# A change to a kernel

A Trainium2 kernel in raw Bass. Each change is traced through the code before it is run; then its result is given, and at the end why.

## The inputs

From the reference program:

~~~python
D_MODEL = 1024
BATCH = 1
SEQ = 256
DEPTH = 1
N_MIXERS = 2
N_ATTN_LAYERS = (DEPTH + N_MIXERS - 1) // N_MIXERS
N_FOURIER_LAYERS = DEPTH // N_MIXERS
N_DIFF_HEADS = 8
DIFF_HEAD_DIM = D_MODEL // N_DIFF_HEADS // 2
DIFF_V_DIM = 2 * DIFF_HEAD_DIM
Q_BLOCK = 128
N_FOURIER_GROUPS = 4
FOURIER_GROUP_DIM = D_MODEL // N_FOURIER_GROUPS
N_EXPERT_GROUPS = 4
EXPERTS_PER_GROUP = 4
N_EXPERTS = N_EXPERT_GROUPS * EXPERTS_PER_GROUP
EXPERT_TOP_K = 2
D_EXPERT = D_MODEL // 2
N_ADA = 6
ADA_INIT_SCALE = 0.5
EPS = 1e-6
N_ATTN_HEADS = 8
ATTN_HEAD_DIM = 64
KV_LATENT = 256
N_IDX_HEADS = 8
IDX_HEAD_DIM = 32
TOPK_MAX = 256
N_RWKV_HEADS = 8
RWKV_HEAD_DIM = 64
DECAY_LORA = 64
AAA_LORA = 64
GATE_LORA = 160
N_GROUPS = 4
EXPERTS_PER_GROUP_2 = 8
N_EXPERTS_2 = N_GROUPS * EXPERTS_PER_GROUP_2
D_EXPERT_2 = 512
TOP_K_EXPERTS = 2
NORM_EPS = 1e-6
GN_EPS = 64e-5
ATTN_W = N_ATTN_HEADS * ATTN_HEAD_DIM
RWKV_W = N_RWKV_HEADS * RWKV_HEAD_DIM
IDX_Q_W = N_IDX_HEADS * IDX_HEAD_DIM
def setup_inputs(seed=0):
    out = dict(first_inputs(seed))
    for name, value in second_inputs(seed + 1).items():
        if name != "x":
            out[name + "_2"] = value
    return out
def setup_inputs(seed=0):
    import zlib
    import numpy as np
    out = dict(_drawn_inputs(seed))
    spreads = {}
    factors = {'norm_mix': 6.666,
     'norm_ffn': 4.158,
     'attn_lam_q1': 3.155,
     'attn_lam_k1': 102.712,
     'attn_lam_q2': 6.639,
     'attn_lam_k2': 8.0,
     'attn_subln': 4.716,
     'router_group_b': 8.0,
     'router_expert_b': 7.964,
     'mix_norm_g_2': 4.313,
     'kv_norm_g_2': 28.621,
     'q_norm_g_2': 30.375,
     'k_norm_g_2': 32.938,
     'rwkv_w2_2': 5.41,
     'rwkv_a0_2': 7.459,
     'rwkv_k_k_2': 200.0,
     'rwkv_k_a_2': 8.0,
     'rwkv_ln_w_2': 200.0,
     'rwkv_ln_b_2': 197.439,
     'moe_norm_g_2': 14.388,
     'router_expert_bias_2': 32.474,
     'rwkv_w0_2': 2.686}
    for name, (base, spread) in spreads.items():
        noise = np.random.default_rng([zlib.crc32(name.encode()), seed]).standard_normal(out[name].shape)
        drawn = base * np.exp(spread * noise) if base else spread * noise
        out[name] = __import__('jax').numpy.asarray(drawn.astype(out[name].dtype))
    for name, factor in factors.items():
        out[name] = (out[name] * factor).astype(out[name].dtype)
    return out
~~~

## The kernel

This version passes the check below. Parts that the changes do not touch are left out, as marked.

~~~python
import math
from contextlib import ExitStack
import numpy as np
import concourse.bass as bass
from concourse import mybir
F32 = mybir.dt.float32
I32 = mybir.dt.int32
ALU = mybir.AluOpType
ACT = mybir.ActivationFunctionType
X = mybir.AxisListType.X
P = 128
S = 256
D = 1024
NT = S // P
KC = D // P
EPS = 1e-6
CELL = 4096
# ... lines 18 to 32 left out
def build(nc, inp, out, debug=None, until=99):
    ctx = ExitStack()
    with ctx:
        def sb(name, cols, dt=F32, parts=P):
            return ctx.enter_context(nc.sbuf_tensor(name, [parts, cols], dt))
        sems = {}
        def sem(name):
# ... lines 40 to 46 stand in the diff
                "p2_loaded1", "p2_loaded2", "p2_loaded3", "branch_loaded0", "branch_loaded1", "out_loaded0"}
        def give_back():
            old = sorted(n for n in sems if n not in KEPT)
            nc.clear_and_free_semaphores([sems.pop(n) for n in old])
# ... lines 51 to 58 left out
        v_step = chain(nc.vector, "v_chain")
        p_step = chain(nc.gpsimd, "p_chain")
# ... lines 61 to 63 left out
        tmp = sb("tmp", CELL)
        x_sb = sb("x_sb", NT * D)
        xn_sb = sb("xn_sb", NT * D)
# ... lines 67 to 69 left out
        ones = sb("ones", P)
        before = sb("before", P)
# ... lines 72 to 87 left out
        x3 = x_sb[:, :].rearrange("p (t d) -> p t d", t=NT)
        xn3 = xn_sb[:, :].rearrange("p (t d) -> p t d", t=NT)
        hT = hT_sb[:, :].rearrange("p (c s) -> p c s", c=KC)
        g_b = gate_rows[:, :].rearrange("p (g d) -> p g d", g=2)
# ... lines 92 to 99 left out
        rowsA = tmp[:, 0:P]
        rowsB = tmp[:, P:2 * P]
        rowsC = tmp[0:16, 2 * P:3 * P]
# ... lines 103 to 105 left out
            return colsB[:, stB[name] + i:stB[name] + i + n]
        lam_in = tmp[:, 512:768].rearrange("p (v d) -> p v d", v=4)
        lam = small[:, 0:8]
        AW = 256
# ... lines 110 to 115 stand in the diff
                                                                        CELL + (i - 4) // 2 * 2 * CELL + (i % 2 + 1) * 2048]
            else:
                a = side[:, ada_turn(i) * 2048:(ada_turn(i) + 1) * 2048]
            return a.rearrange("p (c n) -> p c n", c=8)
        def ada_turn(i):
            return i if i < FIRST_ADA else (i - FIRST_ADA) % 3
        def ada_earlier(i):
            return 0 if i < FIRST_ADA else 1 + (i - FIRST_ADA) // 3
        def load_ada(sp, pieces_):
            for i in pieces_:
                if ada_earlier(i):
                    sp.wait_ge(sem(f"ada_used{ada_turn(i)}"), ada_earlier(i))
                sp.dma_start(side_slot(i), w_cols(inp["ada_w"][0], i * AW, (i + 1) * AW)).then_inc(
                    sem(f"ada_loaded{ada_turn(i)}"), 16)
        def ada_ready(eng, i):
            eng.wait_ge(sem(f"ada_loaded{ada_turn(i)}"), 16 * (ada_earlier(i) + 1))
        ada_count = [0]
        def ada_op(v, i, k):
# ... lines 134 to 145 left out
            else:
                ins.then_inc(sem(f"ada_used{ada_turn(i)}"), 1)
# ... lines 148 to 171 left out
        def ada_wait(eng, n):
            last = {}
            for i in range(n):
                last[ada_turn(i)] = ada_earlier(i) + 1
            for slot, uses in last.items():
                eng.wait_ge(sem(f"ada_used{slot}"), uses)
        def ada_product(pe, i, bank):
            ada_ready(pe, i)
            for j in range(2):
                for k in range(KC):
                    last = pe.matmul(ps[bank][:, 2 * i + j:2 * i + j + 1], side_slot(i)[:, k, j * P:(j + 1) * P],
                                     cond[:, k:k + 1], start=(k == 0), stop=(k == KC - 1))
            last.then_inc(sem(f"ada_used{ada_turn(i)}"), 1)
        def ada_columns(pe, vecs, bank, name, chunks=None):
            for n, m in enumerate(vecs):
                for j in range(KC):
                    if chunks is None or n * KC + j in chunks:
                        last = pe.matmul(ps[bank][:, n * KC + j:n * KC + j + 1], acc[:, m * D + j * P:m * D + (j + 1) * P],
                                         ones[:, 0:1], start=True, stop=True)
            last.then_inc(sem(name), 1)
# ... lines 192 to 199 left out
        def rms_scalar(act, n, scr, ready):
            for t in range(NT):
                act.wait_ge(sem(ready[0]), ready[1 + t])
                act.activation(scr[:, t * D:(t + 1) * D], x3[:, t, :], ACT.Square,
                               accum_out=small[:, 8 + t:9 + t]).then_inc(sem("ssq"), 1)
            act.wait_ge(sem("ms_done"), n + 1)
            act.activation(small[:, 12:14], small[:, 10:12], ACT.Sqrt).then_inc(sem("root"), 1)
        def rms_vector(v, n, out3, weight=None, name="xn_ready"):
            v.wait_ge(sem("ssq"), NT * (n + 1))
            v.tensor_scalar(small[:, 10:12], small[:, 8:10], 1.0 / D, EPS, ALU.mult, ALU.add).then_inc(
                sem("ms_done"), 1)
            v.wait_ge(sem("root"), n + 1)
            v_step(v.reciprocal(small[:, 14:16], small[:, 12:14]))
            for t in range(NT):
                if weight is None:
                    ins = v.tensor_scalar(out3[:, t, :], x3[:, t, :], small[:, 14 + t:15 + t], None, ALU.mult)
                else:
                    ins = v.scalar_tensor_tensor(out3[:, t, :], x3[:, t, :], small[:, 14 + t:15 + t], weight,
                                                 ALU.mult, ALU.mult)
            ins.then_inc(sem(name), 1)
        def hT_tensor(pe, n):
            pe.wait_ge(sem("xn_ready"), n + 1)
            for c in range(KC):
                b = ps[4 + c // 2]
                for t in range(NT):
                    o = (c % 2) * S + t * P
                    last = pe.transpose(b[:, o:o + P], xn3[:, t, c * P:(c + 1) * P], ident[:, :])
                if c % 2:
                    last.then_inc(sem("hT_psum"), 1)
# ... lines 229 to 233 left out
        def hT_vector(v, n):
            for c in HT_VECTOR:
                v.wait_ge(sem("hT_psum"), 4 * n + c // 2 + 1)
                dst, src, scale, shift = hT_args(n, c)
                v.tensor_scalar(dst, src, scale, shift, ALU.mult, ALU.add).then_inc(sem("hT_done_v"), 1)
        def hT_scalar(act, n):
            act.wait_ge(sem("modc_ready"), (1, 2, 3, 4)[n])
            for c in HT_SCALAR:
                act.wait_ge(sem("hT_psum"), 4 * n + c // 2 + 1)
                dst, src, scale, shift = hT_args(n, c)
                act.activation(dst, src, ACT.Identity, scale=scale, bias=shift).then_inc(sem("hT_done_a"), 1)
        def hT_wait(eng, n, c=KC - 1):
            eng.wait_ge(sem("hT_done_v"), 4 * n + len([x for x in HT_VECTOR if x <= c]))
# ... lines 247 to 249 left out
        def router_tensor(pe, k, ne):
            pe.wait_ge(sem(f"router{k}"), 64 if k == 0 else 48)
            rw = tmp[:, 2048:2048 + KC * (4 + ne)].rearrange("p (c n) -> p c n", c=KC)
            for c in range(KC):
                hT_wait(pe, 2 * k + 1, c)
                for t in range(NT):
                    last = pe.matmul(ps[t][:, 0:4 + ne], hT[:, c, t * P:(t + 1) * P], rw[:, c, :],
# ... lines 257 to 262 left out
        MOE = [[inp["expert_w_gate"][0], inp["expert_w_up"][0], inp["expert_w_down"][0]],
# ... lines 264 to 266 left out
        def load_expert(sp, k, cells):
            for i in cells:
                sp.dma_start(expert_cell(i), MOE[k][i % 3][i // 3:i // 3 + 1, :, :].rearrange("o (c p) n -> p (o c) n", p=P)).then_inc(
                    sem(f"moe{k}_loaded{i}"), 16)
        with nc.Block() as block:
            @block.sync
            def _(sp):
# ... lines 274 to 277 left out
                sp.dma_start(x3, inp["x"][0].rearrange("(t p) d -> p t d", p=P)).then_inc(sem("x_loaded"), 16)
                load_ada(sp, range(1, 4))
                sp.wait_ge(sem("rows_zero"), 1)
# ... lines 281 to 300 left out
                for i, m in enumerate((2, 5)):
                    sp.dma_start(g_b[:, i, :], inp["ada_b"][0:1, m * D:(m + 1) * D].broadcast_to((P, D))).then_inc(
# ... lines 303 to 305 left out
            def _(pool):
                p_step(pool.memset(ident[:, :], 0.0))
                pool.affine_select(out=ident[:, :], in_=ident[:, :], compare_op=ALU.not_equal, fill=1.0, base=0,
                                   pattern=[[-1, P]], channel_multiplier=1).then_inc(sem("ident"), 1)
                pool.memset(tmp[:, 0:2 * P], 0.0).then_inc(sem("rows_zero"), 1)
                pool.wait_ge(sem("rows_zero"), 1)
                p_step(pool.memset(ones[:, :], 1.0))
                p_step(pool.memset(headones[:, :], 1.0))
                p_step(pool.affine_select(out=before[:, :], in_=ones[:, :], compare_op=ALU.is_gt, fill=0.0, base=0,
                                          pattern=[[1, P]], channel_multiplier=-1))
                p_step(pool.memset(headones[0:64, 64:128], 0.0))
                p_step(pool.memset(headones[64:128, 0:64], 0.0))
                pool.iota(slot_ids[:, :], pattern=[[1, SLOTS]], base=0, channel_multiplier=0,
                          allow_small_or_imprecise_dtypes=True).then_inc(sem("const"), 1)
            @block.tensor
            def _(pe):
                pe.wait_ge(sem("ident"), 1)
                pe.wait_ge(sem("c_loaded"), 32)
# ... lines 324 to 338 stand in the diff
                act.activation(cond[:, :], ps[2][:, 0:16], ACT.Sigmoid).then_inc(sem("sig_c"), 1)
                rms_scalar(act, 0, xn_sb, ("x_loaded", 16, 16))
            @block.vector
            def _(v):
# ... lines 343 to 353 stand in the diff
                v.wait_ge(sem("cols_done"), 2)
        H = 8
        U = H * NT
        qkT = tmp[:, :].rearrange("p (w h s) -> p w h s", w=2, h=H)
        v3 = xn3
# ... lines 359 to 374 left out
        with nc.Block() as block:
            @block.sync
            def _(sp):
                load_ada(sp, range(8, 12))
                load_attn(sp, (1, 3, 5))
                load_ada(sp, range(12, 24))
                sp.wait_ge(sem("v_psum"), H // 2)
                sp.dma_start(cell(4), w_cols(inp["attn_w_out"][0], 0, 512)).then_inc(sem("wo1_loaded0"), 16)
                load_expert(sp, 0, (0, 2))
                sp.wait_ge(sem("v_psum"), H)
                sp.dma_start(cell(5), w_cols(inp["attn_w_out"][0], 512, 1024)).then_inc(sem("wo1_loaded1"), 16)
                load_expert(sp, 0, (1, 3))
                ada_wait(sp, N_ADA_P)
                load_ada2(sp, range(3))
            @block.gpsimd
            def _(pool):
                for t in range(NT):
                    last = pool.iota(dist[t], pattern=[[-1, S]], base=t * P, channel_multiplier=1,
                                     allow_small_or_imprecise_dtypes=True)
                    last.then_inc(sem("dist"), 1)
            @block.tensor
            def _(pe):
# ... lines 397 to 447 left out
                for h in range(H + 1):
# ... lines 449 to 460 left out
                    else:
                        ada_wait(pe, 24)
# ... lines 463 to 473 left out
                    else:
                        ada_rows(pe, 5, 0, "g_psum")
                        ada_columns(pe, (3, 4), 2, "modc_psum")
# ... lines 477 to 479 left out
            def _(act):
# ... lines 481 to 517 left out
                        act.wait_ge(sem("v_psum"), h + 1)
                        act.activation(v3[:, :, h * P:(h + 1) * P], ps[7][:, 0:S].rearrange("p (t d) -> p t d", t=NT),
                                       ACT.Copy).then_inc(sem("v_out"), 1)
                square(U - 2)
# ... lines 522 to 528 stand in the diff
                for i in range(2):
                    v_step(v.tensor_tensor(lam_in[:, 2 * i, :], lam_in[:, 2 * i, :], lam_in[:, 2 * i + 1, :], ALU.mult))
                    ins = v.tensor_reduce(lam[:, i:i + 1], lam_in[:, 2 * i, :], X, ALU.add)
                ins.then_inc(sem("lam_sums"), 1)
# ... lines 533 to 585 left out
                v.wait_ge(sem("gb_loaded"), 32)
                for i in range(2):
                    v.wait_ge(sem("g_psum"), i + 1)
                    for n in range(2):
# ... lines 590 to 596 stand in the diff
            ne = be.shape[1]
            rw = tmp[:, 2048:2048 + KC * (NG + ne)].rearrange("p (c n) -> p c n", c=KC)
            sp.dma_start(rw[:, :, 0:NG], wg.rearrange("(c p) g -> p c g", p=P)).then_inc(sem(f"router{k}"), 16)
            sp.dma_start(rw[:, :, NG:], we.rearrange("(c p) g -> p c g", p=P)).then_inc(sem(f"router{k}"), 16)
            if bg is not None:
                sp.dma_start(tmp[:, 2400:2400 + NG], bg.broadcast_to((P, NG))).then_inc(sem(f"router{k}"), 16)
            sp.dma_start(tmp[:, 2400 + NG:2400 + NG + ne], be.broadcast_to((P, ne))).then_inc(sem(f"router{k}"), 16)
        oT = hT
        def residual(v, g, i, name):
            t, n = g // 2, g % 2
            v.wait_ge(sem(name), g + 1)
            y = tmp[:, g * 512:(g + 1) * 512]
            v_step(v.tensor_tensor(y, ps[g][:, :], g_b[:, i, n * 512:(n + 1) * 512], ALU.mult))
            xs = x3[:, t, n * 512:(n + 1) * 512]
            v.tensor_tensor(xs, xs, y, ALU.add).then_inc(sem(name + "_x"), 1)
        with nc.Block() as block:
            @block.sync
            def _(sp):
                load_router(sp, 0, inp["router_group_w"][0], inp["router_expert_w"][0].rearrange("d g e -> d (g e)"),
                            inp["router_group_b"], inp["router_expert_b"].rearrange("a g e -> a (g e)"))
                load_ada2(sp, range(3, ADA2_AHEAD))
                sp.wait_ge(sem("y1"), 4)
                load_expert(sp, 0, (4, 5))
# ... lines 620 to 640 left out
            def _(act):
                act.wait_ge(sem("o_ms"), 1)
                act.activation(st_a[:, 16:32], st_a[:, 0:16], ACT.Sqrt).then_inc(sem("o_root"), 1)
                rms_scalar(act, 1, xn_sb, ("y1_x", 2, 4))
                hT_scalar(act, 1)
            @block.vector
            def _(v):
# ... lines 648 to 663 left out
                rms_vector(v, 1, xn3)
                hT_vector(v, 1)
        def route(k, ne, has_bg):
            EP = ne // NG
            NR = NG + ne
            W_TAB = ROUNDS * ne + 2
            rw = tmp[:, 2048:2048 + KC * NR].rearrange("p (c n) -> p c n", c=KC)
            bias = tmp[:, 2400:2400 + NR]
# ... lines 672 to 675 left out
            def t2(*dims):
                n = int(np.prod(dims))
                a = tmp[:, at[0]:at[0] + n]
# ... lines 679 to 690 left out
            cnt, thr, rf = t2(ne), t2(4), t2(4)
            def per(a, n):
                return a.unsqueeze(2).broadcast_to((P, NT, n))
            with nc.Block() as block:
                @block.gpsimd
                def _(pool):
                    pool.iota(prio, pattern=[[-1, 8]], base=8, channel_multiplier=0,
                              allow_small_or_imprecise_dtypes=True).then_inc(sem("prio"), 1)
                @block.tensor
                def _(pe):
                    pe.wait_ge(sem("masked"), k + 1)
                    pe.matmul(ps[1][:, 0:ne], before[:, :], mask[:, 0, 0:ne], start=True, stop=True)
                    pe.matmul(ps[1][:, ne:2 * ne], ones[:, :], mask[:, 0, 0:ne], start=True, stop=False)
                    pe.matmul(ps[1][:, ne:2 * ne], before[:, :], mask[:, 1, 0:ne], start=False, stop=True)
                    pe.matmul(ps[1][:, 2 * ne:3 * ne], ones[:, :], mask[:, 0, 0:ne], start=True, stop=False)
                    pe.matmul(ps[1][:, 2 * ne:3 * ne], ones[:, :], mask[:, 1, 0:ne], start=False, stop=True).then_inc(
                        sem("places"), 1)
                @block.scalar
                def _(act):
                    act.wait_ge(sem("g_shifted"), k + 1)
                    act.activation(gs, gs, ACT.Exp).then_inc(sem("g_exp"), 1)
                    act.wait_ge(sem("d12"), k + 1)
                    act.activation(d12, d12, ACT.Exp).then_inc(sem("d12_exp"), 1)
                @block.vector
                def _(v):
# ... lines 716 to 754 left out
                    for dst, src in ((mask, em_), (gate, ew)):
                        ins = v.tensor_tensor(dst[:, :, 0:ne].rearrange("p t (g e) -> p t g e", g=NG),
                                              ohg.unsqueeze(3).broadcast_to((P, NT, NG, EP)),
                                              src.unsqueeze(2).broadcast_to((P, NT, NG, EP)), ALU.mult)
                        if dst is mask:
# ... lines 760 to 763 left out
                    for q in range(1, ROUNDS):
                        v.tensor_copy(mask[:, :, q * ne:(q + 1) * ne], mask[:, :, 0:ne])
                        v.tensor_copy(gate[:, :, q * ne:(q + 1) * ne], gate[:, :, 0:ne])
                    v.wait_ge(sem("places"), k + 1)
                    pp = ps[1][:, 0:NT * ne].rearrange("p (t n) -> p t n", t=NT)
                    for q in range(ROUNDS):
                        v.tensor_scalar(pos[:, :, q * ne:(q + 1) * ne], pp, -float(q * SLOTS), None, ALU.add)
                    v_step(v.tensor_reduce(cnt[:, 0:1], ps[1][:, 2 * ne:3 * ne], X, ALU.max))
                    for q in range(1, ROUNDS):
                        v_step(v.tensor_scalar(thr[:, q:q + 1], cnt[:, 0:1], float(q * SLOTS), None, ALU.is_gt))
# ... lines 774 to 780 stand in the diff
            mask = mask_t[:, 0:NT * W_TAB].rearrange("p (t n) -> p t n", t=NT)
            gate = gate_t[:, 0:NT * W_TAB].rearrange("p (t n) -> p t n", t=NT)
            xg = hT_sb[:, 0:1024].rearrange("p (c n) -> p c n", c=KC)
            outb = hT_sb[:, 1024:2048]
            hid = tmp[:, 0:FE]
            hidT = tmp[:, FE:2 * FE].rearrange("p (f n) -> p f n", f=FC)
            oh = tmp[:, 1024:1280].rearrange("p (t n) -> p t n", t=NT)
            ohw = tmp[:, 1280:1536].rearrange("p (t n) -> p t n", t=NT)
            pT = tmp[:, 1536:1792]
            zero = tmp[:, 1792:1792 + 512]
            y_ps, gate_ps, up_ps, out_ps = ps[0:4], ps[4], ps[5], ps[6:8]
            n = f"{k}"
            SPARE = {0: {0: 1}, 1: {0: 0, 1: 1}}[k]
            def odd(e, j, par):
                return par == 1 and j == 0 and e in SPARE
            def dst(e, j, par):
                if odd(e, j, par):
                    return side[:, SPARE[e] * CELL:(SPARE[e] + 1) * CELL].rearrange("p (c n) -> p c n", c=KC)
                return expert_cell(3 * e + j)
            def loaded(e, j, par):
                return sem(f"moe{n}_odd{e}" if odd(e, j, par) else f"moe{n}_loaded{3 * e + j}")
# ... lines 802 to 815 stand in the diff
                    if not ahead:
# ... lines 817 to 839 stand in the diff
                    def gather(half):
                        for c in range(4 * half, 4 * half + 4):
                            for t in range(NT):
                                last = pe.matmul((gate_ps, up_ps)[half][:, (c % 4) * P:(c % 4 + 1) * P],
                                                 xn3[:, t, c * P:(c + 1) * P], oh[:, t, :],
                                                 start=(t == 0), stop=(t == NT - 1))
                        last.then_inc(sem("gat_psum" + n), 1)
                    def project(j, bank, par):
                        for c in range(KC):
                            for e in range(2):
                                last = pe.matmul(bank[e * SLOTS:(e + 1) * SLOTS, :], xg[:, c, e * SLOTS:(e + 1) * SLOTS],
                                                 dst(e, j, par)[:, c, :], start=(c == 0), stop=(c == KC - 1))
                        return last
                    def down():
                        for h in range(2):
                            for f in range(FC):
                                for e in range(2):
                                    last = pe.matmul(out_ps[h][e * SLOTS:(e + 1) * SLOTS, :],
                                                     hidT[:, f, e * SLOTS:(e + 1) * SLOTS],
                                                     dst(e, 2, 0)[:, f, h * 512:(h + 1) * 512],
                                                     start=(f == 0), stop=(f == FC - 1))
                        last.then_inc(sem("down_used" + n), 1)
                    def scatter(stop):
                        for t in range(NT):
                            for h in range(2):
                                last = pe.matmul(y_ps[2 * t + h][:, :], pT[:, t * P:(t + 1) * P], outb[:, h * 512:(h + 1) * 512],
                                                 start=False, stop=stop, skip_group_check=True)
                            if stop:
                                last.then_inc(sem("y_done" + n), 1)
                    pe.wait_ge(sem("moe_zero" + n), 1)
                    for b in range(4):
                        pe.matmul(y_ps[b][:, :], zero[:, 0:P], zero, start=True, stop=False, skip_group_check=True)
# ... lines 872 to 874 left out
                    with pe.Fori(0, rounds * (NP // 2)) as i:
                        for par in range(2):
# ... lines 877 to 880 left out
                            project(0, gate_ps, par).then_inc(sem("gate_used" + n), 1)
# ... lines 882 to 891 left out
                            project(1, up_ps, par).then_inc(sem("up_used" + n), 1)
# ... lines 893 to 904 left out
                    pe.wait_ge(sem("out0_done" + n), rounds * NP + 1)
                    pe.wait_ge(sem("out1_done" + n), rounds * NP + 1)
                    scatter(True)
                @block.scalar
                def _(act):
# ... lines 910 to 919 left out
                    with act.Fori(0, rounds * NP) as it:
                        act.wait_ge(sem("gate_used" + n), it + 1)
# ... lines 922 to 924 left out
                        act.wait_ge(sem("down_used" + n), it + 1)
# ... lines 926 to 929 left out
                def _(v):
                    rounds = v.value_load(rounds_i[0:1, 0:1], min_val=1, max_val=ROUNDS)
                    def slots_of(col):
                        for e in range(2):
                            for t in range(NT):
                                if isinstance(col, int):
                                    p1, m1, g1 = [a[:, t, col + e:col + e + 1] for a in (pos, mask, gate)]
                                else:
                                    p1, m1, g1 = [a[:, t, bass.ds(col + e, 1)] for a in (pos, mask, gate)]
# ... lines 939 to 943 left out
                    def body(it, side):
# ... lines 945 to 950 left out
                        v.wait_ge(sem("up_used" + n), it + 1)
# ... lines 952 to 955 left out
                        if side is not None:
                            side(v, it)
                        v.wait_ge(sem("down_used" + n), it + 1)
# ... lines 959 to 964 left out
                    if sides is None:
                        with v.Fori(0, rounds * NP) as it:
                            body(it, None)
                    else:
                        with v.Fori(0, NP) as it:
                            body(it, sides)
                        with v.If(rounds > 1):
# ... lines 972 to 988 stand in the diff
                ws = ada2_slot(j)
                before_ = len([i for i in range(ADA2_AHEAD) if i % 5 == j])
                first_col = ADA2_AHEAD * AW + j * AW + (it * n2 * AW if isinstance(it, int) else 0)
                if eng is nc.sync:
                    cols = (slice(first_col, first_col + AW) if isinstance(it, int) else
                            bass.ds(it * (n2 * AW) + first_col, AW))
# ... lines 995 to 997 left out
                else:
                    a = acc[:, bass.ds(it * (n2 * AW) + first_col, AW)]
# ... lines 1000 to 1008 left out
                            eng.wait_ge(sem("ada2_chain"), it * (n2 * (KC - 1)) + j * (KC - 1) + c + 1)
                        else:
                            ins.then_inc(sem(f"ada2_used{j}"), 1)
# ... lines 1012 to 1018 stand in the diff
            debug(nc, sem, locals())
            return
        give_back()
# ... lines 1022 to 1028 left out
        def p2_load(sp, i, dst, src):
            sp.dma_start(dst, src).then_inc(sem(f"p2_loaded{i % MIX_CELLS}"), 16)
# ... lines 1031 to 1064 left out
        q_tok = tmp[:, 0:1024].rearrange("p (t d) -> p t d", t=NT)
        kvl = tmp[:, 1024:1536].rearrange("p (t d) -> p t d", t=NT)
        qiT = tmp[:, 1536:2048].rearrange("p (c s) -> p c s", c=2)
        kiT = tmp[:, 2048:2304]
        wi_w = tmp[:, 3008:3072].rearrange("p (c n) -> p c n", c=KC)
        krep = tmp[:, 3072:4096].rearrange("p (c n) -> p c n", c=KC)
# ... lines 1071 to 1079 left out
        with nc.Block() as block:
# ... lines 1081 to 1104 left out
            def _(pool):
                pool.memset(mixed[:, 14, :], 0.0).then_inc(sem("mixed_zero"), 1)
                pool.wait_ge(sem("mixed_zero"), 1)
                for m in (M_STRICT, M_INCL, M_16, M_OFF, M_16L, chunk_of):
                    p_step(pool.memset(m, 0.0 if m is M_OFF else 1.0))
# ... lines 1110 to 1130 left out
            def _(pe):
                ada_columns(pe, (0, 1), 1, "modc_psum")
                ada_columns(pe, (3, 4), 2, "modc_psum")
# ... lines 1134 to 1166 left out
                pe.wait_ge(sem("pj_kv_out"), 1)
                pe.wait_ge(sem("pj_qi_out"), 1)
                for m in range(SHIFT_NOW):
# ... lines 1170 to 1177 stand in the diff
                    act.activation(q_tok[:, t, :], ps[t][:, :], ACT.Copy).then_inc(sem("pj_q_out"), 1)
                act.wait_ge(sem("pj_kv"), 1)
                act.activation(tmp[:, 1024:1536], ps[2][:, :], ACT.Copy).then_inc(sem("pj_kv_out"), 1)
                act.wait_ge(sem("pj_qi"), 1)
                act.activation(tmp[:, 1536:2048], ps[3][:, :], ACT.Copy).then_inc(sem("pj_qi_out"), 1)
# ... lines 1183 to 1188 left out
                    shifted_own(act, m)
            @block.vector
            def _(v):
# ... lines 1192 to 1200 stand in the diff
                v.tensor_scalar(omm, colsB[:, MU0:MU0 + 15], -1.0, 1.0, ALU.mult, ALU.add).then_inc(sem("omm"), 1)
                v.wait_ge(sem("gb2_loaded"), 32)
                for i in range(2):
                    v.wait_ge(sem("g_psum"), i + 3)
                    for n in range(2):
                        a = g_b[:, i, n * 512:(n + 1) * 512]
# ... lines 1207 to 1235 left out
        with nc.Block() as block:
            @block.sync
            def _(sp):
                sp.wait_ge(sem("pj_shift"), 12)
                load_gates(sp, 1)
                sp.wait_ge(sem("pj_shift"), 15)
                load_gates(sp, 2)
            @block.gpsimd
            def _(pool):
                pool.iota(dst2, pattern=[[P, NT], [-1, S]], base=0, channel_multiplier=1,
                          allow_small_or_imprecise_dtypes=True).then_inc(sem("dst2"), 1)
                for t in range(NT):
                    pool.wait_ge(sem("idx_score"), t + 1)
                    pool.affine_select(out=work[:, t, :], in_=work[:, t, :], compare_op=ALU.is_ge, fill=-BIG, base=t * P,
                                       pattern=[[-1, S]], channel_multiplier=1).then_inc(sem("idx_causal"), 1)
                pool.wait_ge(sem("drop_raw"), 1)
                for t in range(NT):
                    pool.affine_select(out=drop[:, t, :], in_=drop[:, t, :], compare_op=ALU.is_ge, fill=-1.0, base=t * P,
                                       pattern=[[-1, S]], channel_multiplier=1).then_inc(sem("drop"), 1)
# ... lines 1255 to 1352 left out
            def _(act):
# ... lines 1354 to 1358 left out
                act.activation(acc[:, 4096:5120], tmp[:, 0:1024], ACT.Square).then_inc(sem("q_sq"), 1)
# ... lines 1360 to 1395 left out
            def _(v):
# ... lines 1397 to 1410 left out
                head_norm(acc[:, 4096:5120], 16, "q_sq", "q_ms", "q_root", tmp[:, 0:1024], "q_normed")
# ... lines 1412 to 1493 left out
        tl = tmp[:, :].rearrange("p (w c s) -> p w c s", w=4, c=4)
        rT_, aT_, kT_, bT_ = [tmp[:, i * 1024:(i + 1) * 1024] for i in range(4)]
# ... lines 1496 to 1503 left out
        with nc.Block() as block:
            @block.gpsimd
            def _(pool):
                p_step(pool.memset(t1, 1.0))
                pool.memset(t1.rearrange("p (n c) -> p n c", c=C)[:, :, 0:1], 0.0).then_inc(sem("scan_mask"), 1)
# ... lines 1509 to 1650 left out
        SS = xn_sb[:, :].rearrange("p (q c d) -> p q c d", q=4, c=NC)
# ... lines 1652 to 1658 left out
        with nc.Block() as block:
# ... lines 1660 to 1666 left out
            def _(sp):
                load_gates(sp, 3)
                for i, name in enumerate(("w_branch_attn_2", "w_branch_rwkv_2")):
                    sp.wait_ge(sem("side_gate"), 2 + 8 * (i + 1))
                    sp.dma_start(branch_w[i], inp[name][0].rearrange("(c p) n -> p c n", p=P)).then_inc(
                        sem(f"branch_loaded{i}"), 16)
# ... lines 1673 to 1676 left out
            def _(pool):
                cm = chunk_of.unsqueeze(2).broadcast_to((P, 4, 64))
                for u in range(16):
                    h, t, js, q, b = inst(u)
                    if u >= 2:
                        pool.wait_ge(sem("i_maps"), u - 1)
                    for i, src in enumerate((b_tk, v_tk)):
                        p_step(pool.tensor_tensor(exp_v[b][:, i * S:(i + 1) * S].rearrange("p (c d) -> p c d", c=4),
                                                  src[:, t, h * 64:(h + 1) * 64].unsqueeze(1).broadcast_to((P, 4, 64)), cm, ALU.mult))
                    pool.memset(small[:, 60:61], 0.0).then_inc(sem("i_spread"), 1)
                    pool.wait_ge(sem("i_spread"), u + 1)
            @block.tensor
            def _(pe):
# ... lines 1690 to 1767 left out
                for pair in range(8):
                    for k, (fa, fb) in enumerate(zip(steps(2 * pair), steps(2 * pair + 1))):
                        fa()
                        fb()
                        if k in GATE_AFTER:
                            gate_product(3 * pair + GATE_AFTER.index(k))
            @block.scalar
            def _(act):
                def steps(u):
                    h, t, js, q, b = inst(u)
                    B = 4 * b
                    def sq(n, dst):
                        def f():
                            act.wait_ge(sem(f"i_sq{b}"), 3 * (u // 2) + n)
                            k = 2 if n < 3 else 1
                            act.activation(mat(b, dst, k), ps[B][:, 0:k * P], ACT.Copy).then_inc(sem(f"i_q{b}"), 1)
# ... lines 1784 to 1801 left out
                for pair in range(8):
                    for k, (fa, fb) in enumerate(zip(steps(2 * pair), steps(2 * pair + 1))):
                        if k in (0, 5):
                            gate_sigmoid(3 * pair + k // 5)
                        fa()
                        fb()
                    gate_sigmoid(3 * pair + 2)
            @block.vector
            def _(v):
                v_step(v.memset(SS[:, :, 0, :], 0.0))
                def steps(u):
# ... lines 1813 to 1824 left out
                    def grown(n, src, dst):
                        def f():
                            v.wait_ge(sem(f"i_gr{b}"), 4 * (u // 2) + n)
                            v.tensor_tensor(mat(b, dst), ps[B + 1][:, 0:P], mat(b, src), ALU.add).then_inc(sem(f"i_pt{b}"), 1)
# ... lines 1829 to 1848 left out
                for pair in range(8):
                    for fa, fb in zip(steps(2 * pair), steps(2 * pair + 1)):
# ... lines 1851 to 1860 left out
        with nc.Block() as block:
            @block.sync
            def _(sp):
                sp.dma_start(out_w[0], w_cols(inp["w_out_2"][0], 0, 512)).then_inc(sem("out_loaded0"), 16)
# ... lines 1865 to 1919 left out
            def _(act):
                act.wait_ge(sem("y_centred"), 1)
                act.activation(sq7, acc[:, 2048:3072], ACT.Square).then_inc(sem("y_sq"), 1)
                act.wait_ge(sem("y_var"), 1)
                act.activation(st7, st7, ACT.Sqrt).then_inc(sem("y_root"), 1)
# ... lines 1925 to 1980 left out
        with nc.Block() as block:
            @block.sync
            def _(sp):
                sp.dma_start(out_w[1], w_cols(inp["w_out_2"][0], 512, 1024)).then_inc(sem("out_loaded1"), 16)
                load_router(sp, 1, inp["router_group_w_2"][0], inp["router_expert_w_2"][0], None, inp["router_expert_bias_2"])
                load_expert(sp, 1, (5,))
                sp.wait_ge(sem("branch_out"), 8)
                load_expert(sp, 1, (0, 3, 1))
                sp.wait_ge(sem("y3"), 4)
                load_expert(sp, 1, (4, 2))
# ... lines 1991 to 2012 left out
            def _(act):
                load_sqrt(act, 2)
                rms_scalar(act, 4, xn_sb, ("y3_x", 2, 4))
                hT_scalar(act, 3)
            @block.vector
            def _(v):
                for m in range(8):
                    v.wait_ge(sem("branch"), m + 1)
                    y, h_, g_ = [a.rearrange("p (t n) -> p t n", t=NT) for a in
                                 (ps[4 + m % 4][:, 0:S], mrg_half[:, m, :], mrg[:, m, :])]
                    v_step(v.tensor_tensor(h_, y, gates_sb[:, 2 + m // 4, m % 4, :, :], ALU.mult))
                    v.tensor_tensor(g_, h_, gates_sb[:, m // 4, m % 4, :, :], ALU.add).then_inc(sem("branch_out"), 1)
                for g in range(4):
                    residual(v, g, 0, "y3")
                rms_vector(v, 4, xn3)
                hT_vector(v, 3)
        if debug and until <= 8:
# ... lines 2030 to 2041 stand in the diff
def kernel(**inputs):
    import concourse.bacc as bacc
    from concourse.bass_utils import run_bass_kernel_spmd
    nc = bacc.Bacc("TRN2", target_bir_lowering=False, num_devices=1)
    arrays, inp = {}, {}
    for name, value in inputs.items():
# ... lines 2048 to 2051 left out
        inp[name] = nc.dram_tensor("in_" + name, a.shape, mybir.dt.from_np(a.dtype), kind="ExternalInput").ap()
# ... lines 2053 to 2056 left out
~~~

## The check

Each version is built for the chip and then run in the instruction-level simulator with its race detector on. The run must end, and the outputs must be finite and agree with the reference within bounds. A version can fail by a data race, a semaphore race, a deadlock, NaN or inf, wrong values, a read of memory that it has not written, or a refusal by the build. The simulator fills memory that was never written with NaN and refuses most reads of bytes that still belong to an earlier tile.

## Change 1, to the kernel above

~~~diff
--- before.py
+++ after.py
@@ -40,7 +40,7 @@
             if name not in sems:
                 sems[name] = nc.alloc_semaphore(name)
             return sems[name]
-        KEPT = {"v_chain", "p_chain", "ssq", "ms_done", "root", "x_ready", "xn_ready", "hT_psum", "hT_done_v",
+        KEPT = {"v_chain", "p_chain", "ssq", "ms_done", "root", "x_ready", "x_new0", "xn_ready", "hT_psum", "hT_done_v",
                 "hT_done_a", "modc_ready",
                 "modc_psum", "g_psum", "g_out", "prio", "logits", "masked", "places", "g_shifted", "g_exp", "d12",
                 "d12_exp", "nf_loaded", "ada2_used0", "ada2_used1", "ada2_used2", "pj_shift", "kv_up_loaded", "mixed_own", "mixed_done", "p2_loaded0",
@@ -110,6 +110,7 @@
         N_ADA_P = 6 * D // AW
         FIRST_ADA = 8
         ADA_TENSOR = (2, 5)
+        FIRST_COLS = FIRST_ADA - len(ADA_TENSOR)
         def side_slot(i):
             if i < FIRST_ADA:
                 a = side[:, i * 2048:(i + 1) * 2048] if i < 4 else ring[:, CELL + (i - 4) // 2 * 2 * CELL + i % 2 * 2048:
@@ -324,15 +325,17 @@
                 pe.transpose(ps[2][:, 0:16], rowsC, ident[0:16, 0:16]).then_inc(sem("c_psum"), 1)
                 hT_tensor(pe, 0)
                 pe.wait_ge(sem("cond"), 1)
-                for i in ADA_TENSOR:
-                    ada_product(pe, i, 1)
-                    if i == ADA_TENSOR[0]:
-                        pe.wait_ge(sem("const"), 1)
+                pe.wait_ge(sem("const"), 1)
+                for i in range(FIRST_ADA):
+                    if i in ADA_TENSOR:
+                        ada_product(pe, i, 1)
+                    else:
+                        pe.wait_ge(sem(f"ada_used{ada_turn(i)}"), 1)
+                        ada_columns(pe, (0, 1), 1, "modc_psum", (2 * i, 2 * i + 1))
+                    if i == 4:
                         pe.wait_ge(sem("rows_loaded"), 16 * N_ROW_DMAS)
                         pe.transpose(ps[0][:, 0:P], rowsA, ident[:, :])
                         pe.transpose(ps[0][:, P:2 * P], rowsB, ident[:, :]).then_inc(sem("cols_psum"), 1)
-                ada_wait(pe, 8)
-                ada_columns(pe, (0, 1), 1, "modc_psum", [c for c in range(2 * KC) if c // 2 not in ADA_TENSOR])
             @block.scalar
             def _(act):
                 act.wait_ge(sem("c_psum"), 1)
@@ -343,11 +346,12 @@
                 v.wait_ge(sem("sig_c"), 1)
                 v.tensor_tensor(cond[:, :], cond[:, :], ps[2][:, 0:16], ALU.mult).then_inc(sem("cond"), 1)
                 v.wait_ge(sem("cond"), 1)
-                rms_vector(v, 0, xn3)
                 for i in range(FIRST_ADA):
                     for k in range(KC):
                         if i not in ADA_TENSOR:
                             ada_op(v, i, k)
+                    if i == 0:
+                        rms_vector(v, 0, xn3)
                 v.wait_ge(sem("cols_psum"), 1)
                 v.tensor_copy(colsA[:, :], ps[0][:, 0:P]).then_inc(sem("cols_done"), 1)
                 v.tensor_copy(colsB[:, :], ps[0][:, P:2 * P]).then_inc(sem("cols_done"), 1)
@@ -522,7 +526,7 @@
                 square(U - 1)
             @block.vector
             def _(v):
-                v.wait_ge(sem("modc_psum"), 1)
+                v.wait_ge(sem("modc_psum"), FIRST_COLS)
                 fill_modc(v, 1, 0, KC, ps[1], 0, KC, colA("norm_mix", 0, KC), colA("ada_b", 0, KC), colA("ada_b", KC, KC))
                 hT_vector(v, 0)
                 v.wait_ge(sem("lam_loaded"), 64)
@@ -590,7 +594,7 @@
                         a = g_b[:, i, n * 512:(n + 1) * 512]
                         ins = v.tensor_tensor(a, ps[(6, 0)[i] + n][:, :], a, ALU.add)
                     ins.then_inc(sem("g_out"), 1)
-                v.wait_ge(sem("modc_psum"), 2)
+                v.wait_ge(sem("modc_psum"), FIRST_COLS + 1)
                 fill_modc(v, 2, 2 * KC, 3 * KC, ps[2], 0, KC, colA("norm_ffn", 0, KC), colA("ada_b", 3 * KC, KC), colA("ada_b", 4 * KC, KC))
         NG = 4
         def load_router(sp, k, wg, we, bg, be):
@@ -774,7 +778,7 @@
                     v_step(v.tensor_tensor(rf[:, 0:1], thr[:, 1:2], thr[:, 2:3], ALU.add))
                     v_step(v.tensor_tensor(rf[:, 0:1], rf[:, 0:1], thr[:, 3:4], ALU.add))
                     v_step(v.tensor_scalar(rounds_i[:, :], rf[:, 0:1], 1.0, None, ALU.add))
-        def experts(k, ne, sides=None, more_loads=None, ahead=True):
+        def experts(k, ne, sides=None, afterwards=None, ahead=True):
             NP = ne // 2
             W_TAB = ROUNDS * ne + 2
             pos = pos_t[:, 0:NT * W_TAB].rearrange("p (t n) -> p t n", t=NT)
@@ -802,14 +806,20 @@
             def wait_loaded(pe, e, j, i, par):
                 own = j == 0 and e in SPARE
                 pe.wait_ge(loaded(e, j, par), 16 * i + 16 if own else 32 * i + 16 * par + 16)
-            def load_pair(sp, pair, it, par):
+            def load_weights(sp, e, j, pair, par):
+                w = MOE[k][j][bass.ds(2 * pair + e, 1), :, :].rearrange("o (c p) n -> p (o c) n", p=P)
+                sp.dma_start(dst(e, j, par), w).then_inc(loaded(e, j, par), 16)
+            def load_spared(sp, pair, it, par):
+                if not isinstance(it, int):
+                    sp.wait_ge(sem("gate_used" + n), it - 1)
+                for e in SPARE:
+                    load_weights(sp, e, 0, pair, par)
+            def load_rest(sp, pair, it, par):
                 for j in range(3):
                     for e in range(2):
-                        own = j == 0 and e in SPARE
-                        if not (own and isinstance(it, int)):
-                            sp.wait_ge(sem(("gate_used", "up_used", "down_used")[j] + n), it - 1 if own else it)
-                        w = MOE[k][j][bass.ds(2 * pair + e, 1), :, :].rearrange("o (c p) n -> p (o c) n", p=P)
-                        sp.dma_start(dst(e, j, par), w).then_inc(loaded(e, j, par), 16)
+                        if j or e not in SPARE:
+                            sp.wait_ge(sem(("gate_used", "up_used", "down_used")[j] + n), it)
+                            load_weights(sp, e, j, pair, par)
             with nc.Block() as block:
                 @block.sync
                 def _(sp):
@@ -817,23 +827,27 @@
                         load_expert(sp, k, (0, 3, 1, 4, 2, 5))
                     if sides is not None:
                         sides(sp, 0)
-                    load_pair(sp, 1, 1, 1)
+                    load_spared(sp, 1, 1, 1)
+                    with sp.Fori(1, NP // 2) as i:
+                        for par in (1, 0):
+                            it = 2 * i - par
+                            load_spared(sp, it + 1, it + 1, 1 - par)
+                            load_rest(sp, it, it, par)
+                            if sides is not None:
+                                sides(sp, it)
+                    load_rest(sp, NP - 1, NP - 1, 1)
                     if sides is not None:
-                        sides(sp, 1)
-                    with sp.Fori(1, NP // 2) as i:
-                        for par in range(2):
-                            load_pair(sp, 2 * i + par, 2 * i + par, par)
-                            if sides is not None:
-                                sides(sp, 2 * i + par)
+                        sides(sp, NP - 1)
                     rounds = sp.value_load(rounds_i[0:1, 0:1], min_val=1, max_val=ROUNDS)
                     with sp.If(rounds > 1):
                         with sp.Fori(1, rounds) as q:
                             with sp.Fori(0, NP // 2) as i:
                                 for par in range(2):
-                                    load_pair(sp, 2 * i + par, q * NP + 2 * i + par, par)
+                                    load_spared(sp, 2 * i + par, q * NP + 2 * i + par, par)
+                                    load_rest(sp, 2 * i + par, q * NP + 2 * i + par, par)
                     sp.nop()
-                    if more_loads is not None:
-                        more_loads(sp)
+                    if afterwards is not None:
+                        afterwards(sp)
                 @block.tensor
                 def _(pe):
                     rounds = pe.value_load(rounds_i[0:1, 0:1], min_val=1, max_val=ROUNDS)
@@ -972,17 +986,19 @@
                             with v.Fori(NP, rounds * NP) as it:
                                 body(it, None)
                         v.nop()
-                    for g in range(4):
-                        t, h = g // 2, g % 2
-                        v.wait_ge(sem("y_done" + n), t + 1)
-                        y = tmp[:, 2304 + (g % 2) * 512:2304 + (g % 2 + 1) * 512]
-                        v_step(v.tensor_tensor(y, y_ps[g][:, :], g_b[:, 1, h * 512:(h + 1) * 512], ALU.mult))
-                        xs = x3[:, t, h * 512:(h + 1) * 512]
-                        ins = v.tensor_tensor(xs, xs, y, ALU.add)
-                        if g < 3:
-                            v_step(ins)
-                        else:
-                            ins.then_inc(sem("x_ready"), 1)
+                    def y_of(g):
+                        return tmp[:, 2304 + g * 512:2304 + (g + 1) * 512] if g < 3 else tmp[:, 0:512]
+                    for g in range(5):
+                        if g < 4:
+                            t, h = g // 2, g % 2
+                            v.wait_ge(sem("y_done" + n), t + 1)
+                            v.tensor_tensor(y_of(g), y_ps[g][:, :], g_b[:, 1, h * 512:(h + 1) * 512], ALU.mult).then_inc(
+                                sem("gy" + n), 1)
+                        if g:
+                            t, h = (g - 1) // 2, (g - 1) % 2
+                            v.wait_ge(sem("gy" + n), g)
+                            xs = x3[:, t, h * 512:(h + 1) * 512]
+                            v.tensor_tensor(xs, xs, y_of(g - 1), ALU.add).then_inc(sem("x_new" + n), 1)
         def ada2_side(eng, it):
             n2 = ADA2_PER_PAIR
             for j in range(n2):
@@ -1012,7 +1028,7 @@
         route(0, 16, True)
         if until > 4:
             experts(0, 16, sides=ada2_side,
-                    more_loads=lambda sp: sp.dma_start(
+                    afterwards=lambda sp: sp.dma_start(
                         g_b[:, 0, :], inp["norm_final"].rearrange("(a n) -> a n", a=1).broadcast_to((P, D))).then_inc(
                             sem("nf_loaded"), 16))
         if debug and until <= 5:
@@ -1170,8 +1186,8 @@
                     shifted_product(pe, m)
             @block.scalar
             def _(act):
-                rms_scalar(act, 2, xn_sb, ("x_ready", 1, 1))
-                rms_scalar(act, 3, xn_sb, ("x_ready", 2, 2))
+                rms_scalar(act, 2, xn_sb, ("x_new0", 2, 4))
+                rms_scalar(act, 3, xn_sb, ("x_ready", 1, 1))
                 hT_scalar(act, 2)
                 for t in range(NT):
                     act.wait_ge(sem("pj_q"), t + 1)
@@ -1192,9 +1208,9 @@
                 v.wait_ge(sem("nf_loaded"), 16)
                 rms_vector(v, 2, x3, weight=g_b[:, 0, :], name="x_ready")
                 rms_vector(v, 3, xn3)
-                v.wait_ge(sem("modc_psum"), 3)
+                v.wait_ge(sem("modc_psum"), FIRST_COLS + 2)
                 fill_modc(v, 3, 0, KC, ps[1], 0, KC, colA("mix_norm_g_2", 0, KC), colB("ada_b_2", 0, KC), colB("ada_b_2", KC, KC))
-                v.wait_ge(sem("modc_psum"), 4)
+                v.wait_ge(sem("modc_psum"), FIRST_COLS + 3)
                 fill_modc(v, 4, 2 * KC, 3 * KC, ps[2], 0, KC, colA("moe_norm_g_2", 0, KC), colB("ada_b_2", 3 * KC, KC),
                           colB("ada_b_2", 4 * KC, KC))
                 hT_vector(v, 2)
@@ -2030,12 +2046,12 @@
             debug(nc, sem, locals())
             return
         route(1, 32, False)
-        experts(1, 32)
-        with nc.Block() as block:
-            @block.sync
-            def _(sp):
-                sp.dma_start(out[0].rearrange("(t p) d -> p t d", p=P), x3).then_inc(sem("stored"), 16)
-                sp.wait_ge(sem("stored"), 16)
+        def store(sp):
+            for t in range(NT):
+                sp.wait_ge(sem("x_new1"), 2 * t + 2)
+                sp.dma_start(out[0, t * P:(t + 1) * P, :], x3[:, t, :]).then_inc(sem("stored"), 16)
+            sp.wait_ge(sem("stored"), 16 * NT)
+        experts(1, 32, afterwards=store)
         if debug:
             debug(nc, sem, locals())
 OUT_SHAPE = (1, S, D)
~~~

### Trace

1. The hunks, in order.
 - KEPT gains "x_new0".
 - FIRST_COLS = 8 - 2 = 6.
 - Tensor, first block: per-piece loop over i in 0..7, products or columns into ps[1], waits on `ada_used`, `modc_psum` incremented per non-tensor piece, row transposes into ps[0] after i == 4.
 - Vector, first block: `rms_vector(v, 0, xn3)` moves behind the ada ops of piece 0.
 - `modc_psum` thresholds 1, 2, 3, 4 become 6, 7, 8, 9.
 - experts: `load_pair` splits into `load_spared` and `load_rest`; sync loop reordered; `afterwards` renamed.
 - Expert tail on vector: `gy`/`x_new` semaphores, y buffers at tmp 2304, 2816, 3328 and 0.
 - Scalar of the second part: `x_new0` 2, 4, then `x_ready` 1.
 - Output store moves into the sync queue of experts(1).

2. Deadlock in the first block? The old tensor stream ran hT_tensor(pe, 0), which waits `xn_ready` 1, before the ada products. That is unchanged. Vector now does the 8 ops of piece 0 and then rms_vector. Piece 0 needs cond (already waited) and its load. Scalar's rms_scalar feeds `ssq` independently after sig_c. Tensor holds hT_tensor until xn_ready; vector reaches it needing of tensor only the transpose of rowsC, which stands before hT_tensor. Vector's later pieces 1, 3, 4, 6, 7 need only loads. Vector then waits `cols_psum`, which tensor signals after i == 4, needing `ada_used` of pieces 0, 1, 3, 4, all issued earlier on vector. No cycle.

3. Chained vector ops: does interposing rms_vector break a chain count? ada_op lines 134 to 145 are left out; the visible end is `else: ins.then_inc(sem(f"ada_used{ada_turn(i)}"), 1)`, so k below 7 uses some chain. v_step increments and waits on `v_chain`; a running count in emission order fits any position. rms_vector's v_step comes between whole pieces. The last op of piece 0 increments `ada_used0`, and piece 1 writes different acc columns. The omitted body limits this, but nothing printed is disturbed.

4. Are the tensor-side waits sufficient and exact? ada_turn(i) = i for i < 8, so each wait is `ada_used{i}` >= 1. Turns 0, 1, 2 are reused by pieces 8 and up, loaded and used in the next block. For piece 2 in ADA_TENSOR, ada_product increments `ada_used2`. Piece i covers columns i*256 to (i+1)*256 of acc, namely 128-column chunks 2i and 2i+1. ada_columns with vecs (0, 1) indexes chunk n*8+j with acc column m*1024 + j*128: i = 0 gives 0, 1; i = 3 gives 6, 7; i = 4 gives n = 1, j = 0, 1, acc 1024 to 1279; i = 7 gives 14, 15. Products for pieces 2 and 5 write ps[1] columns 4, 5 and 10, 11, as 2*i+j. All 16 columns are covered once, and the 12 others match the old list. The rms_vector on vector does not write acc.

5. `start=True` groups interleaved in one bank: ada_product accumulates over k within a column, with its 8 matmuls consecutive; no other ps[1] matmul comes between. ada_columns groups are single matmuls. A clear of has_written bits leaves data, as the Trainium skill states for PSUM, so completed columns remain. Each group is closed before the next.

6. `ones` is read by ada_columns: `pe.wait_ge(sem("const"), 1)` now stands before the loop. Pool's const increment follows p_step waits after ones. Covered. Does anything hold const back on tensor? Pool waits only on its own `rows_zero` and `p_chain`. Closed.

7. modc_psum counts. First block: pieces 0, 1, 3, 4, 6, 7 give 6 increments. Second block's ada_columns(pe, (3, 4)) gives 7. Second part's two give 8 and 9. `ada_columns` ends with one increment per call. Thresholds 6, 7, 8, 9 match; tensor matmuls complete in order. KEPT already includes modc_psum. Vector reads ps[1] in block two after 6, so all columns are in.

8. Transposes in ps[0] after i == 4: the same bank is read by vector after `cols_psum`. In between tensor writes ps[1] only. hT_tensor writes ps[4..7]. rowsA, rowsB need `rows_loaded`, waited. No bank meeting.

9. Expert loads. NP = 8 for k = 0, SPARE {0: 1}. Old order: pair 1, then 2, ... New: load_spared(1), then for i = 1..3: par 1: it = 2i-1; load_spared(2i, 2i, par 0); load_rest(2i-1, par 1); sides(2i-1). par 0: it = 2i; load_spared(2i+1, ..., par 1); load_rest(2i, par 0); sides(2i). i = 1: spared 2, rest 1, side 1, spared 3, rest 2, side 2. i = 3: spared 6, rest 5, spared 7, rest 6. Afterwards rest 7, side 7. Every pair 0..7 is covered once: 0 by load_expert, spared 1..7, rest 1..7, sides 0..7. For NP = 16, i to 7: spared to 15, rest to 14, then rest 15.

10. Slot safety and deadlock. load_spared with register it waits `gate_used` >= it - 1: pair 2, par 0, target expert_cell(0), needs gate of pair 0 done, `gate_used` >= 1 = it - 1. Right. Pair 3 par 1 waits >= 2, so pair 1 is finished with side. Pair 1 has int it, no wait, side slot first used. load_rest waits it: pair 1 waits >= 1 since j = 1, 2 cells are shared by both parities. For pair 1, load_rest on loop expressions has it = 1: >= 1, fine. j == 0, e == 1 for k = 0 is not spared and shares one cell: wait gate_used >= it. Same as before.
 Cycle test: spared 2 waits for gate_used >= 1, met by project of pair 0, whose loads are issued beforehand. rest 1's last wait is down_used >= 1. down of pair 0 might trail on tensor behind pair 1's gate? The tensor lines 877 to 904 are partly left out, yet old load_pair had the identical wait before loading pair 1's rest, and down(pair 0)'s requirement on sync is only pair-0 loads. If gate of pair 1 preceded down of pair 0 in the program, pair 1's gate weights must be loadable without down_used >= 1: rest loads j = 0, e = 1 first, waiting gate_used only, then j = 1, waiting up_used >= 1, then j = 2. The order within rest is j ascending as before. spared 2's wait gate_used >= 1 is the one rest 1 also starts with for k = 0. For k = 1 both e are spared, so pair 1 gate is loaded at once; rest starts with up_used >= 1. Spared 3 waits gate_used >= 2 before rest 2: project of pair 1 needs spared 1 and, for k = 0, rest 1's first load, both issued. No cycle.

11. Semaphore counts for loads. wait_loaded: own: 16*i + 16 on own semaphore; others 32*i + 16*par + 16. Spared par 0: moe loaded{0}: load 0 gives 16, pair 2 32, each in series; two DMAs in flight on one semaphore? Pair 2's DMA waits gate_used >= 1, after pair 0 was consumed, so 16 was reached. Pair 4 waits gate_used >= 3, after pair 2 was consumed. Safe. Does side space for SPARE conflict with ada2 slots? Pair 1's spared load is at the same place as before, after sides(sp, 0), and later par 1 spared loads use that same side slot. For k = 1, side free at start as before.

12. Does moving sides(sp, it) relative to loads matter? side it = 1 formerly preceded loads of pair 2, now follows rest 1 and spared 2. ada2 waits on `ada2_used` of vector, which acts in its body it, before waiting down_used. sides(sp, 1) loads the weights for vector's iteration 1; its wait needs vector's side at an earlier iteration. Sync has issued rest 1 before side 1, as the old order did. Spared 2's wait precedes side 1: gate_used >= 1, from tensor pair 0; free of vector's side 1. Spared it+1 requires gate_used >= it, meaning gate of pair it-1, before rest it. Gate of pair it-1 needs only earlier loads, and gathering needs vector's one-hot for pair it-1. Could vector be blocked in its side it-2, needing ada2 data issued by sides(sp, it-2 or less)? Those precede. In the old order the rest's down_used >= it wait was at least as strong. The register argument `it` is 2 * i - par, with sides evaluating it * (n2*AW) + first_col: an expression multiplied again, as 2 * i + par was. Final side gets int 7: ada2_side for int: `slice(first_col, first_col + AW)` with first_col including it*n2*AW. Correct for sync. Waits for int it on lines 995 to 997 are left out; with int 1 the old code took the same branch, and with 0.
 Final load_rest(sp, NP - 1, ...) gets int pair: bass.ds(15, 1) is legal as bass.ds(3, 1) was for pair 1. sp.wait_ge with int 7 fine. In the old function, int it for j ≥ 1 also waited with it = 1.

13. Rounds part: load_spared(2i+par, q*NP+2i+par): waits it - 1, register expression; rest waits it. At q = 1, i = 0: pair 0, it 8, par 0: gate_used >= 7. That slot was used by pair 6, done at count 7. Same order as the old.

14. Expert tail. y_of: g 0: tmp[2304:2816]; g 1: 2816:3328; g 2: 3328:3840; g 3: tmp[0:512], which is hid. hid is written by vector or scalar and read by transposes; the y_done wait follows out-done for every iteration, so all hid uses precede on the tensor. Scalar's or vector's writes to hid precede tensor's use. g = 3 waits y_done 2. 3328 to 3840: what else lies in tmp there? Old y used 2304 to 3328. The route temporaries via t2 start at an unseen `at[0]`, read in an earlier block on vector. In the experts, tmp beyond 1792+512 = 2304 is otherwise not shown used, except unseen lines. Block ends join the engines. With k = 0, tmp in the next part is reloaded after a block.

15. Ordering of y and x: `gy` counts g+1 at each mult; the add of g-1 waits gy >= g, which includes mult g-1, and mults complete in order on the strict-FIFO vector. Emission: mult 0; mult 1, wait gy 1, add 0; mult 2, wait 2, add 1; ... g = 4: wait 4, add 3. `if g < 4` guards y_ps[4]. Does the wait meet exactly? gy >= 1 with mult 1 possibly in flight: vector finishes mult 0 first. Adjacent instructions touch different memory: add 0 on x3 t0 h0, add 1 other half. y_of(3) at tmp[0:512] is disjoint from others. Last body op of vector on hid was consumed earlier. g_b half reads only.
 PSUM: with mult reading y_ps[0], y_ps[1] after y_done 1 while tensor writes ps[2], ps[3] for t = 1: distinct banks, as before.

16. gy0, x_new0: names not in KEPT are cleared at give_back; gy0 was finished in its block. x_new0 kept, value 4. Semaphore re-use: gy1 is new. Is `x_ready` kept and its count now 1? Formerly x_ready 1 from experts(0), 2 from rms_vector 2. Experts(1) also incremented it. Now rms_vector(2, name="x_ready") gives 1, and scalar waits `("x_ready", 1, 1)`: ready[1+t] = 1 for both. Correct. rms_scalar 2 waits x_new0 2, then 4: met already. Is x_ready waited elsewhere, in left-out lines? The diff shows vector lines around 1192 only from nf_loaded; the lines before at 1192 are context immediately after `def _(v):`, and begin with the nf_loaded wait. Other users in left-out lines cannot be told, though a diff touching all shown consumers suggests none.
 Race: rms_scalar 3 writes xn_sb scratch after rms_scalar 2 on the same engine, unchanged. rms_vector 2 writes x3 while scalar squares it? ssq >= 6 gates it. Unchanged.

17. The store. In experts(1), `afterwards(sp)` runs after sp.nop(), waits x_new1 >= 2, stores t = 0, then >= 4, t = 1. Adds complete in order: x_new1 2 means adds 0 and 1, both halves of t = 0. Vector's adds 2, 3 write x3[:, 1], disjoint from the DMA's read of x3[:, 0]. `stored` wait 32 after both: final value, exact. out[0, 0:128, :] and x3[:, 0, :] are [128, 1024] each. Sync reaches the tail after loads only. Does sync's waiting within the block hold anyone up? Tensor's loads are already issued. Debug for the earlier part is untouched; clearing semaphores does not follow.

18. `x_new1` and `gy1` semaphore count: a few more allocations; give_back frees early ones. First-part adds are gy0 and x_new0; the number of pieces is otherwise similar. Many moe, ada, ada2 names exist, and the total cannot be formed exactly on the shown lines.

19. Weighing. The riskiest new access is the spared weight load one pair ahead into expert_cell(0), closed by `sp.wait_ge(sem("gate_used" + n), it - 1)`; next is y_of(3) over hid, closed by the y_done wait behind out-done of every pair. No printed line yields a fault, the leftover doubt resting in omitted lines such as other `x_ready` users and side overlap. The forecast is a pass.

Verdict before the run: it passes the check (chance of passing: 83 in 100).

### Result

The version passed the check.

## Why change 1 passed

A near version failed with a data race:

~~~text
RaceCondition: Single-core race (core 0)
READ(ones) without proper synchronization with prior op WRITE(ones) which is Pool instruction #9, but this READ is only synchronized with Pool instructions through #7.
Prior Instruction I-103 :  PL Memset wait:S[rows_zero]>=1 out=[dt.float32@ones_set:[[128, 128], [1, 128]]] mode=Const constant=1065353216  update:S[p_chain]++1
Current Instruction I-138 :  PE Matmult wait:S[ada_used0]>=1 out=[dt.float32@ps1_set:[[512, 128], [1, 1]]] in=[dt.float32@ones_set:[[128, 128], [1, 1]], dt.float32@acc_set:[[6144, 128], [1, 128]]] start_tensor_calc=True stop_tensor_calc=True tile_size=(128, 128) tile_position=(0, 0) 
~~~

From that version to this one:

~~~diff
--- before.py
+++ after.py
@@ -326,4 +326,5 @@
                 hT_tensor(pe, 0)
                 pe.wait_ge(sem("cond"), 1)
+                pe.wait_ge(sem("const"), 1)
                 for i in range(FIRST_ADA):
                     if i in ADA_TENSOR:
@@ -333,5 +334,4 @@
                         ada_columns(pe, (0, 1), 1, "modc_psum", (2 * i, 2 * i + 1))
                     if i == 4:
-                        pe.wait_ge(sem("const"), 1)
                         pe.wait_ge(sem("rows_loaded"), 16 * N_ROW_DMAS)
                         pe.transpose(ps[0][:, 0:P], rowsA, ident[:, :])
~~~

The riskiest new access is `ada_columns(pe, (0, 1), 1, "modc_psum", (2 * i, 2 * i + 1))` at `i = 0`. It reads `ones[:, 0:1]`, written by Pool's `memset(ones[:, :], 1.0)`. The kernel before the change made all its column matmuls after the loop, and `pe.wait_ge(sem("const"), 1)` had already stood behind the product of piece 2. The change brings the columns of pieces 0 and 1 ahead of that place, so the wait must move too. Here it stands before the loop. Pool increments `const` on its last iota, behind the `p_step` of the `ones` memset, so the write is complete.

The near version kept the wait under `if i == 4:`, after that piece's columns, so the columns of pieces 0, 1, 3 and 4 all preceded it. Its message names exactly this pair: Pool memset I-103, instruction #9, writing `ones`, and matmul I-138 waiting only for `ada_used0` and reading `ones` and `acc`. That semaphore reports `acc` ready and says nothing of `ones`; the tensor queue was synchronized with Pool through #7 only. The deciding rule, that a cross-engine read needs a wait covering the writer, comes from the message and from the Trainium skill's overview, which says the engines synchronize only through semaphores. `modc_psum` also fits: six early increments, then thresholds 6 to 9.

The trace in hindsight. The forecast was right. Step 6 decided it: it saw that `ones` is read inside the loop, and closed it with the `const` wait placed before the loop, the line whose later position raced. Step 19 misplaced the risk: it ranked the spared weight load first, though the old `load_pair` already waited `it - 1` for that load, and it did not list the read of `ones`, which is where the near version raced. Step 3 rested on the omitted body of `ada_op`, steps 10 and 12 partly on omitted tensor and ada2 lines, step 14 on omitted users of `hid`, and step 18 on an unformed semaphore total, a guess. The pass settles, for the build and for the paths that these inputs run in the simulator, the doubts about other `x_ready` users, the overlap of side space, the load order and the semaphore total. It settles nothing about a chip; that was not run.

To carry over. When one late batch of matmuls is split into earlier pieces, check that the wait for every operand, constants written by another engine included, precedes the first piece that reads it; a wait for the data operand need not cover the constant.
